# A change to a kernel

A Trainium2 kernel in raw Bass. Each change is traced through the code before it is run; then its result is given, and at the end why.

## The inputs

From the reference program:

~~~python
D_MODEL = 1024
BATCH = 1
SEQ = 512
DEPTH = 1
N_HEADS_A = D_MODEL // 128
HEAD_DIM_A = 64
A_QK_WIDTH = N_HEADS_A * 2 * HEAD_DIM_A
A_V_WIDTH = N_HEADS_A * 2 * HEAD_DIM_A
N_HEADS_B = D_MODEL // 128
DK_B = 128
DV_B = 128
B_QK_WIDTH = N_HEADS_B * DK_B
B_V_WIDTH = N_HEADS_B * DV_B
CONV_B = 4
CHUNK_B = 64
N_BRANCH = 2
D_FF = ((8 * D_MODEL // 3 + 127) // 128) * 128
CONV_FF = 3
D_PLE = 256
N_BUCKETS = 32
MAX_DISTANCE = 128
Q_BLOCK = 128
EPS = 1e-6
NEG_INF = -1e30
SPLITS = (A_QK_WIDTH, A_QK_WIDTH, A_V_WIDTH, B_QK_WIDTH, B_QK_WIDTH, B_V_WIDTH, B_V_WIDTH, N_HEADS_B, N_HEADS_B, N_BRANCH * D_MODEL)
D_IN = sum(SPLITS)
kernel_name = "hybrid_diffattn_gdn_convffn_block"
_drawn_inputs = setup_inputs
def setup_inputs(seed: int = 0) -> dict:
    key = jax.random.key(seed)
    ks = jax.random.split(key, 26)
    f32 = jnp.float32
    nrm = lambda k, shape, s: jax.random.normal(k, shape, f32) * s
    gain = lambda k, shape: 1.0 + 0.02 * jax.random.normal(k, shape, f32)
    dt = jnp.exp(jax.random.uniform(ks[10], (DEPTH, N_HEADS_B), f32, math.log(1e-3), math.log(1e-1)))
    return {
        "x": nrm(ks[0], (BATCH, SEQ, D_MODEL), 1.0),
        "p": nrm(ks[1], (DEPTH, BATCH, SEQ, D_PLE), 1.0),
        "w_in": nrm(ks[2], (DEPTH, D_MODEL, D_IN), D_MODEL ** -0.5),
        "attn_norm": gain(ks[3], (DEPTH, D_MODEL)),
        "qnorm_a": gain(ks[4], (DEPTH, HEAD_DIM_A)),
        "knorm_a": gain(ks[5], (DEPTH, HEAD_DIM_A)),
        "lam_a": nrm(ks[6], (DEPTH, 4, HEAD_DIM_A), 0.1),
        "subln_a": gain(ks[7], (DEPTH, 2 * HEAD_DIM_A)),
        "rel_bias": nrm(ks[8], (N_BUCKETS, N_HEADS_A), 0.3),
        "conv_b": nrm(ks[9], (DEPTH, CONV_B, 2 * B_QK_WIDTH + B_V_WIDTH), CONV_B ** -0.5),
        "a_log_b": jnp.log(jax.random.uniform(ks[11], (DEPTH, N_HEADS_B), f32, 1.0, 16.0)),
        "dt_bias_b": dt + jnp.log(-jnp.expm1(-dt)),
        "onorm_b": gain(ks[12], (DEPTH, DV_B)),
        "w_br_a": nrm(ks[13], (DEPTH, A_V_WIDTH, D_MODEL), A_V_WIDTH ** -0.5),
        "w_br_b": nrm(ks[14], (DEPTH, B_V_WIDTH, D_MODEL), B_V_WIDTH ** -0.5),
        "w_out": nrm(ks[15], (DEPTH, D_MODEL, D_MODEL), D_MODEL ** -0.5),
        "ffn_norm": gain(ks[16], (DEPTH, D_MODEL)),
        "w_up": nrm(ks[17], (DEPTH, D_MODEL, 2 * D_FF), D_MODEL ** -0.5),
        "conv_ff": nrm(ks[18], (DEPTH, CONV_FF, 2 * D_FF), CONV_FF ** -0.5),
        "conv_ff_bias": nrm(ks[19], (DEPTH, 2 * D_FF), 0.01),
        "w_down": nrm(ks[20], (DEPTH, D_FF, D_MODEL), D_FF ** -0.5),
        "ple_norm": gain(ks[21], (DEPTH, D_MODEL)),
        "w_ple_gate": nrm(ks[22], (DEPTH, D_MODEL, D_MODEL), D_MODEL ** -0.5),
        "w_ple_proj": nrm(ks[23], (DEPTH, D_PLE, D_MODEL), D_PLE ** -0.5),
    }
def setup_inputs(seed=0):
    import zlib
    import numpy as np
    out = dict(_drawn_inputs(seed))
    spreads = {}
    factors = {'attn_norm': 3.555,
     'qnorm_a': 7.974,
     'knorm_a': 6.906,
     'subln_a': 52.531,
     'onorm_b': 42.52,
     'ffn_norm': 12.279,
     'conv_ff_bias': 24.311,
     'ple_norm': 200.0,
     'rel_bias': 4.738,
     'p': 8.0,
     'w_ple_gate': 8.0,
     'w_ple_proj': 8.0}
    for name, (base, spread) in spreads.items():
        noise = np.random.default_rng([zlib.crc32(name.encode()), seed]).standard_normal(out[name].shape)
        drawn = base * np.exp(spread * noise) if base else spread * noise
        out[name] = __import__('jax').numpy.asarray(drawn.astype(out[name].dtype))
    for name, factor in factors.items():
        out[name] = (out[name] * factor).astype(out[name].dtype)
    return out
~~~

## The kernel

This version passes the check below. Parts that the changes do not touch are left out, as marked.

~~~python
import math
from contextlib import ExitStack
import numpy as np
import concourse.bass as bass
from concourse import mybir
F32 = mybir.dt.float32
F32R = mybir.dt.float32r
ALU = mybir.AluOpType
ACT = mybir.ActivationFunctionType
AX_X = mybir.AxisListType.X
P = 128
T = 512
NT = T // P
D = 1024
KD = D // P
H = 8
# ... lines 17 to 21 left out
PLE = 256
KP = PLE // P
# ... lines 24 to 26 left out
COLS = {"qa": 0, "ka": D, "va": 2 * D, "qb": 3 * D, "kb": 4 * D, "vb": 5 * D, "zb": 6 * D,
# ... lines 28 to 31 left out
PA_ATTN, PA_FFN, PA_PLE, PA_CONV, PA_QN, PA_KN, PA_SUB, PA_ON = 0, 8, 16, 24, 120, 121, 122, 123
# ... lines 33 to 59 left out
        self.number = number
        self.slot = slot
        self.arrival = arrival
        self.bank = bank
        self.uses = uses
class Segment:
    def __init__(self, stream, turns, slots, banks):
        self.first, self.turns, self.slots, self.banks = stream.count, turns, slots, banks
        self.slot0, self.bank0 = dict(stream.slot), dict(stream.bank)
        stream.count += turns * len(slots)
        for s in slots:
            stream.slot[s] = stream.slot.get(s, 0) + turns
        for b in banks:
            stream.bank[b] = stream.bank.get(b, 0) + turns
    def at(self, n, turn=0):
        turn, n = turn + n // len(self.slots), n % len(self.slots)
        s, b = self.slots[n], self.banks[n]
        return Chunk(turn * len(self.slots) + (self.first + n), s,
                     turn * self.slots.count(s) + (self.slot0.get(s, 0) + self.slots[:n].count(s) + 1),
                     b, turn * self.banks.count(b) + (self.bank0.get(b, 0) + self.banks[:n].count(b)))
# ... lines 80 to 84 left out
class Stream:
    def __init__(self):
        self.count, self.slot, self.bank = 0, {}, {3: 1}
        self.ba = Segment(self, 1, [0], [0])
        self.first = Segment(self, 1, [1, 2, 3], [1, 0, 2])
        self.lead = Segment(self, 1, [0, 1, 2, 3, 0, 1], [1, 0, 2, 1, 2, 0])
        self.heads = Segment(self, H - 2, [2, 3, 0, 1, 2, 0, 1], [1, 0, 2, 1, 0, 2, 1])
# ... lines 92 to 98 stand in the diff
        for name, n in FFN_ORDER:
            if name == "up":
# ... lines 101 to 108 left out
def build(nc, x, p, w_in, attn_norm, qnorm_a, knorm_a, lam_a, subln_a, rel_bias, conv_b, a_log_b,
          dt_bias_b, onorm_b, w_br_a, w_br_b, w_out, ffn_norm, w_up, conv_ff, conv_ff_bias, w_down,
          ple_norm, w_ple_gate, w_ple_proj, consts, out):
    stream = Stream()
    ctx = ExitStack()
    with ctx:
        def sb(name, shape, dt=F32, stack=ctx):
            return stack.enter_context(nc.sbuf_tensor(name, shape, dt))
        sems = {}
        def sem(name):
            if name not in sems:
                sems[name] = ctx.enter_context(nc.semaphore(name))
            return sems[name]
# ... lines 122 to 124 left out
        hn_hi = sb("hn_hi", [P, KD, T], F32R)
        hn_lo = sb("hn_lo", [P, KD, T], F32R)
        sq = sb("sq", [P, C_HOT * P])
        pt = sb("pt", [P, 3 * P])
        sm = sb("sm", [P, 64])
        def const(n):
            return sq[:, n * P:(n + 1) * P]
        ident, flip, cum, half, ones, mask = map(const, range(6))
        room = ExitStack()
        mx_hi = sb("mx_hi", [P, KD, T], F32R, room)
        mx_lo = sb("mx_lo", [P, KD, T], F32R, room)
# ... lines 136 to 142 left out
        o_a = sb("o_a", [P, H, T])
# ... lines 144 to 154 stand in the diff
        prow = sb("prow", [P, 3, P], F32, first)
# ... lines 156 to 166 left out
        qb, kb, vb, zb = (sb(n, [P, T], F32, ws) for n in ("qb", "kb", "vb", "zb"))
# ... lines 168 to 180 left out
        ws = ExitStack()
        oa_hi, oa_lo, ob_hi, ob_lo = (
            sb(n, [P, H, T], F32R, ws) for n in ("oa_hi", "oa_lo", "ob_hi", "ob_lo"))
        x_back = sb("x_back", [P, NT, D], F32, ws)
        sg = [sb(f"sg{n}", [P, T], F32, ws) for n in range(2)]
        ws.close()
        ws = ExitStack()
# ... lines 188 to 197 left out
        yT = [sb(f"yT{n}", [P, T], F32, late) for n in range(2)]
        late.close()
        ws.close()
        bank = [ctx.enter_context(nc.psum_tensor(f"bank{b}", [P, T], F32)) for b in range(8)]
        def tiles(b):
            return bank[b][:, :].rearrange("p (t c) -> p t c", c=P)
        dram_line = nc.dram_tensor("bias_line", (H, LINE), F32, kind="Internal").ap()
        w_in0, w_up0, w_down0, gate0, proj0 = w_in[0], w_up[0], w_down[0], w_ple_gate[0], w_ple_proj[0]
        bra0, brb0, wout0 = w_br_a[0], w_br_b[0], w_out[0]
# ... lines 207 to 214 left out
        def dyn(t, i):
            return t[:, bass.ds(i, 1), :].rearrange("p a t -> p (a t)")
# ... lines 217 to 219 left out
        high_ready, low_ready, product_ready = sem("w_high"), sem("w_low"), sem("product")
        bank_free = [sem(f"bank_read{b}") for b in range(4)]
        block = ctx.enter_context(nc.Block())
        @block.sync
        def _(sp):
            def load(c, w, col0, k=KD, row0=0):
                if not isinstance(c.number, int):
                    split = sp.to_reg(c.number - 2)
                    sp.wait_ge(sem("consts_in"), 16)
                    sp.wait_ge(low_ready, split)
                elif c.number > 2:
                    sp.wait_ge(low_ready, c.number - 2)
                src = w[row0:row0 + k * P, bass.ds(col0, P)].rearrange("(k p) n -> p k n", p=P)
                sp.dma_start(raw[c.slot][:, 0:k, :], src).then_inc(arrived[c.slot], 16)
            for t in range(NT):
                sp.dma_start(x_tok[:, t, :], x[0, t * P:(t + 1) * P, :]).then_inc(sem(f"x_in{t}"), 16)
                if t == 0:
                    sp.dma_start(sq[:, :], consts[:, 0:C_HOT * P]).then_inc(sem("consts_in"), 16)
# ... lines 238 to 248 left out
            for plane, row, src in rows:
                sp.dma_start(prow[row:row + src.shape[0], plane, :], src).then_inc(sem("params_in"), 16)
            for half_ in range(2):
                for row, src in ((PA_QN, qnorm_a), (PA_KN, knorm_a)):
                    sp.dma_start(prow[row:row + 1, 0, half_ * 64:half_ * 64 + 64], src).then_inc(sem("params_in"), 16)
            sp.dma_start(hot[:, :], consts[0:33, C_HOT * P:]).then_inc(sem("small_in"), 16)
            sp.dma_start(tab[0:32, :], rel_bias).then_inc(sem("small_in"), 16)
            sp.dma_start(lamr[:, :, :], lam_a[0].partition_broadcast(P)).then_inc(sem("small_in"), 16)
            sp.dma_start(alog[:, :], a_log_b[0].partition_broadcast(P)).then_inc(sem("small_in"), 16)
            sp.dma_start(dtb[:, :], dt_bias_b[0].partition_broadcast(P)).then_inc(sem("small_in"), 16)
# ... lines 259 to 263 left out
            sp.wait_ge(sem("line_ready"), 1)
            sp.dma_start(dram_line, line[:, :]).then_inc(sem("line_out"), 16)
            sp.wait_ge(sem("line_out"), 16)
            skew = bass.AP(tensor=dram_line.tensor, offset=0, ap=[[1, P], [LINE, H], [1, 256]])
            sp.dma_start(slope[:, :, :], skew).then_inc(sem("slope_in"), 16)
            for n, name in enumerate(LEAD[3:]):
                load(stream.lead.at(3 + n), w_in0, COLS[name] + (AHEAD[name] - 1) * P)
            with sp.Fori(0, H - 2) as h:
                for n, name in enumerate(TURN):
                    load(stream.heads.at(n, h), w_in0, h * P + (COLS[name] + AHEAD[name] * P))
# ... lines 274 to 284 stand in the diff
            with sp.Fori(0, KD // 4) as n:
                for q in range(4):
                    load(stream.out.at(q, n), wout0, n * (4 * P) + q * P)
            for name, part in FFN_ORDER:
                if name == "up":
# ... lines 290 to 293 left out
                    if part == 0:
                        sp.wait_ge(product_ready, stream.up[0].first)
                        sp.dma_start(p_tok[:, :, :], p[0, 0].rearrange("(t q) c -> q t c", q=P)).then_inc(sem("p_in"), 16)
# ... lines 297 to 308 left out
            with sp.Fori(0, KD) as n:
                sp.wait_ge(sem("y_ready"), n + 1)
                sp.dma_start(out[0, :, bass.ds(n * P, P)].rearrange("(t p) c -> p t c", p=P),
                             y_tok[:, :, bass.ds(n * P, P)]).then_inc(sem("stored"), 16)
            sp.wait_ge(sem("stored"), 16 * KD)
        @block.gpsimd
        def _(pool):
            def split(c, k=KD):
                pool.wait_ge(high_ready, c.number + 1)
                pool.tensor_tensor(wlo[c.slot][:, 0:k, :], raw[c.slot][:, 0:k, :],
                                   whi[c.slot][:, 0:k, :].bitcast(F32), ALU.subtract).then_inc(low_ready, 1)
            def both(c):
                if isinstance(c.number, int):
                    come, multiplied = c.arrival * 16, c.number - 2
                else:
                    come, multiplied = pool.to_reg(c.arrival * 16), pool.to_reg(c.number - 2)
                    pool.wait_ge(sem("consts_in"), 16)
                pool.wait_ge(arrived[c.slot], come)
                pool.wait_ge(product_ready, multiplied)
                pool.tensor_copy(whi[c.slot][:, :, :], raw[c.slot][:, :, :]).then_inc(high_ready, 1)
                split(c)
# ... lines 330 to 333 left out
            with pool.Fori(0, H - 2) as h:
                for n in range(7):
                    both(stream.heads.at(n, h))
# ... lines 337 to 349 stand in the diff
                else:
                    segments.append((stream.down[part], [FFN_PARTS[part]] * 4))
            segments.append((stream.ple, [KD, KP] * 2))
            for seg, ks in segments:
                with pool.Fori(0, seg.turns) as n:
                    for q in range(4):
                        split(seg.at(q, n), ks[q])
        @block.tensor
# ... lines 358 to 369 stand in the diff
                                       start=(i == 0 and n == 0), stop=last)
                    if i < k - 1:
                        yield
                if more is not None:
                    mm = more(acc)
                mm.then_inc(product_ready, 1)
                yield
            def run(*gens):
                for g in gens:
                    for _ in g:
                        pass
            class Fill:
                def __init__(self, *gens):
                    self.gens = list(gens)
                def step(self, n=1):
                    for _ in range(n):
                        while self.gens:
                            try:
                                next(self.gens[0])
                                break
                            except StopIteration:
                                self.gens.pop(0)
# ... lines 392 to 400 left out
            pe.transpose(bank[7][:, 2 * P:2 * P + 88], prow[0:88, 2, :], ident[0:88, 0:88]).then_inc(sem("params_T"), 1)
            pe.matmul(bank[6][0:H, 0:LINE], tab[:, :], hot[:, :], start=True, stop=True).then_inc(sem("line_mm"), 1)
# ... lines 403 to 430 left out
            def qk_sum(h, n, c):
                pe.wait_ge(sem("a_sq"), h * 2 + (n + 1))
                pe.matmul(bank[c.bank][:, :], half, sqr[n][:, :], start=True, stop=True).then_inc(sem("a_sum"), 1)
            def v_turn(h):
                pe.wait_ge(sem("va_raw"), h + 1)
                pe.wait_ge(sem("oa_done"), h + 1)
# ... lines 437 to 441 left out
            pe.wait_ge(sem("bias_ready"), H // 2)
            def scores(h, i):
                if i == 0:
                    pe.wait_ge(sem("qka_ready"), h * 2 + 3)
                    if not isinstance(h, int) or h > 0:
                        pe.wait_ge(sem("b_r"), h * 2)
# ... lines 448 to 466 left out
            def b_sum(h, n):
# ... lines 468 to 479 stand in the diff
                    for t in range(NT):
# ... lines 481 to 487 left out
                    pe.wait_ge(sem("ob_done"), h + 1)
# ... lines 489 to 495 stand in the diff
                if delta:
# ... lines 497 to 500 left out
                if attention:
# ... lines 502 to 517 stand in the diff
                        pe.wait_ge(sem("xi"), h * 5 + n)
# ... lines 519 to 527 stand in the diff
                        if n < 5:
                            for t in range(NT):
                                mm = pe.matmul(tiles(5)[:, t, :], xt[:, t, :], ui[:, t, :], start=True, stop=True)
                            mm.then_inc(sem("level_v"), 1)
# ... lines 532 to 538 stand in the diff
                        scores(a, n // 2 + 1)
                    if n == 2 and more_a:
                        qk_sum(h + 2, 1, at("ka"))
                if delta:
                    pe.wait_ge(sem("xt"), h * 6 + 6)
                    for t in range(NT):
                        mm = pe.matmul(tiles(5)[:, t, :], kbe[:, t, :], xt[:, t, :], start=True, stop=True)
                    mm.then_inc(sem("w_mm"), 1)
# ... lines 547 to 553 stand in the diff
                for c in range(NC):
                    t, r = c // 2, slice(64 * (c % 2), 64 * (c % 2) + 64)
                    cs = slice(c * CH, (c + 1) * CH)
                    if delta:
# ... lines 558 to 560 left out
                        pe.matmul(bank[5][r, 0:P], wt_[:, t, r], state[:, :], start=True, stop=True).then_inc(sem("ws"), 1)
# ... lines 562 to 584 left out
                    mm.then_inc(sem("g_rows"), 1)
                    b_sum(a, 1)
# ... lines 587 to 593 stand in the diff
                return lambda name: seg.at(names.index(name), h)
            turn(-1, place(stream.lead, LEAD), fill_of(stream.lead, LEAD), delta=False)
# ... lines 596 to 613 stand in the diff
                pe.matmul(bank[4][:, :], ones, (sqn, (s0, tn))[stage][c % 2][:, :], start=(c == 0),
                          stop=(c == KD - 1)).then_inc(sem("n_sum"), 1)
# ... lines 616 to 627 left out
            for name, part in FFN_ORDER:
                first_k, k = 8 * FFN_HALF[part], FFN_PARTS[part]
                if name == "up":
# ... lines 631 to 633 left out
                    if part == 0:
                        pe.wait_ge(sem("p_in"), 16)
                        for c in range(KP):
# ... lines 637 to 643 stand in the diff
                        with pe.Fori(0, KD // 4) as n:
                            for q in range(4):
                                run(gemm(stream.down[part].at(q, n), fa_hi, fa_lo, k, first_k))
                    else:
                        for n in range(KD):
                            run(gemm(stream.down[part].at(n), fa_hi, fa_lo, k, first_k))
                            if n > 0:
# ... lines 651 to 656 stand in the diff
                    mm = pe.transpose(tiles(5)[:, t, :], yT[q][:, t * P:(t + 1) * P], ident)
# ... lines 658 to 670 left out
        def _(act):
            for name in ("a_exp",):
                act.sem_inc(sem(name), 1)
            def done(ins, name, value):
                ins.then_inc(sem(name) if isinstance(name, str) else name, 1)
                act.wait_ge(sem(name) if isinstance(name, str) else name, value)
# ... lines 677 to 679 left out
            def high(c):
                act.wait_ge(arrived[c.slot], c.arrival * 16)
                if not isinstance(c.number, int) or c.number > 2:
                    act.wait_ge(product_ready, c.number - 2)
                done(nc.scalar.activation(whi[c.slot][:, :, :], raw[c.slot][:, :, :], ACT.Copy), high_ready, c.number + 1)
# ... lines 685 to 696 left out
            for c in range(KD):
                act.wait_ge(sem("x_T"), c + 1)
                done(nc.scalar.activation(hn_hi[:, c, :], bank[3 + c % 2][:, :], ACT.Copy,
                                          scale=pt[:, PA_ATTN + c:PA_ATTN + c + 1]), "h_high", c + 1)
            def prep_qk(h, n, c):
                dst = (qa_raw, ka_raw)[n]
                act.wait_ge(product_ready, c.number + 1)
                act.wait_ge(sem("qka_ready"), h * 2 + 1)
# ... lines 705 to 711 left out
            def prep_v(h, c):
                act.wait_ge(product_ready, c.number + 1)
                done(nc.scalar.activation(va_raw[:, :], bank[c.bank][:, :], ACT.Copy), bank_free[c.bank], c.uses + 1)
                act.sem_inc(sem("va_raw"), 1)
# ... lines 716 to 739 left out
            def softmax(h, i):
# ... lines 741 to 743 left out
                for j in range(2):
                    done(nc.scalar.activation(pr[j][:, 0:w], bank[3 + j][:, 0:w], ACT.Exp,
                                              bias=ast[:, 2 + j:3 + j], accum_out=ast[:, 4 + j:5 + j]),
                         "a_exp", h * 8 + (2 * i + j + 1) + 1)
            def keep_w(h, i):
                act.wait_ge(sem("a_turned"), h * 4 + (i + 1) + 1)
                done(nc.scalar.activation(wT[:, 0:i + 1, i * P:(i + 1) * P], tiles(3)[:, 0:i + 1, :], ACT.Copy),
                     "a_wT", h * 4 + (i + 1))
# ... lines 752 to 762 left out
            def turn(h, at, delta=True, attention=True, more_a=True):
                a = h + 1
# ... lines 765 to 770 stand in the diff
                    prep_qk(h + 2, 0, at("qa"))
                if attention:
# ... lines 773 to 779 left out
                for n in range(1, 6):
                    if delta:
                        act.wait_ge(sem("level_u"), h * 5 + n)
                        done(nc.scalar.activation(ui[:, :, :], tiles(7), ACT.Copy), "ui", h * 5 + n)
# ... lines 784 to 789 stand in the diff
                            act.wait_ge(sem("vb_ready"), h + 1)
                            act.wait_ge(sem("ob_done"), h + 1)
                            done(nc.scalar.activation(zb[:, :], bank[c.bank][:, :], ACT.Copy), "zb_raw", h + 1)
# ... lines 793 to 800 stand in the diff
                        if more_a:
                            prep_r(h + 2, 1, at("ka"))
                    if n == 4 and attention:
# ... lines 804 to 812 stand in the diff
                    act.wait_ge(sem("a_out"), a + 1)
# ... lines 814 to 828 left out
                if more_a:
                    prep_v(h + 2, at("va"))
# ... lines 831 to 836 stand in the diff
            def place(seg, names, h=0):
                return lambda name: seg.at(names.index(name), h)
            turn(-1, place(stream.lead, LEAD), delta=False)
            with act.Fori(0, H - 2) as h:
                turn(h, place(stream.heads, TURN, h))
# ... lines 842 to 859 stand in the diff
                src = bank[c.bank][:, :]
                done(nc.scalar.activation(x1[:, n, :], src, ACT.Copy), "x1_ready", n + 1)
# ... lines 862 to 865 left out
                if n == 0:
                    act.wait_ge(product_ready, stream.out.first)
                done(nc.scalar.activation(sqn[n % 2][:, :], src, ACT.Square), bank_free[c.bank], c.uses + 1)
                act.sem_inc(sem("n_sq"), 1)
# ... lines 870 to 874 left out
            for name, part in FFN_ORDER:
                if name == "up":
                    seg = stream.up[part]
# ... lines 878 to 902 left out
                ple_turn(n, 4)
# ... lines 904 to 911 stand in the diff
                ins.then_inc(sem(name) if isinstance(name, str) else name, 1)
                dve.wait_ge(sem(name) if isinstance(name, str) else name, value)
            def link(ins):
                links[2] += 1
                ins.then_inc(sem("vector_step"), 1)
                dve.wait_ge(sem("vector_step"), links[0] + links[2])
            def section():
                links[0], links[2] = links[0] + links[2], 0
            def loop(turns, body):
                section()
                base = links[0]
                per = count_links(body)
                with dve.Fori(0, turns) as i:
                    links[0], links[2] = i * per + base, 0
                    body(i)
                assert links[2] == per, (links, per)
                links[0], links[2] = base + per * turns, 0
# ... lines 929 to 956 left out
            dve.wait_ge(product_ready, c.number + 1)
            link(V.tensor_copy(ba_sb[:, :], bank[c.bank][0:16, :]))
            done(V.tensor_copy(ba_sb[:, 0:1], ba_sb[:, 0:1]), "ba_copied", 1)
            dve.sem_inc(bank_free[c.bank], 1)
# ... lines 961 to 1009 left out
            def conv(h, n, c):
# ... lines 1011 to 1020 left out
                def end():
                    done(V.scalar_tensor_tensor(out=y[:, 3:], in0=src[:, 0:T - 3], scalar=tap(0),
                                                in1=y[:, 3:], op0=ALU.mult, op1=ALU.add), bank_free[c.bank], c.uses + 1)
                    dve.sem_inc(sem("b_conv"), 1)
# ... lines 1025 to 1032 left out
            def steps(*lists):
# ... lines 1034 to 1042 left out
            def head_start(h):
                for n, scale in ((0, P ** -0.5), (1, 1.0)):
                    dve.wait_ge(sem("b_r"), h * 2 + (n + 1))
# ... lines 1046 to 1049 left out
                for t in range(NT):
                    ins = V.scalar_tensor_tensor(out=dec[:, t, :], in0=tiles(7)[:, t, :],
# ... lines 1052 to 1055 left out
                    else:
                        done(ins, "g_rows_read", h + 1)
                        dve.sem_inc(sem("dec_arg"), 1)
            def turn(h, at, vb_at, delta=True, attention=True, more_a=True):
# ... lines 1060 to 1072 left out
                if delta:
                    done(V.tensor_tensor(xt[:, :, :], ident.unsqueeze(1).to_broadcast([P, NT, P]), ct[0][:, :, :],
                                         ALU.subtract), "xt", h * 6 + 1)
                    make_ct(h, 1)
# ... lines 1077 to 1082 stand in the diff
                if attention:
                    maxima(a, 1)
                if delta:
# ... lines 1086 to 1089 left out
                    dve.wait_ge(sem("vb_T"), h + 1)
# ... lines 1091 to 1096 left out
                for n in range(1, 6):
# ... lines 1098 to 1109 left out
                    if n == 4 and delta:
                        dve.wait_ge(sem("b_sigmoid"), h * 4 + 4)
# ... lines 1112 to 1117 stand in the diff
                if delta:
# ... lines 1119 to 1121 left out
                for c in range(NC):
                    t, r = c // 2, slice(64 * (c % 2), 64 * (c % 2) + 64)
                    if delta:
                        dve.wait_ge(sem("ws"), h * 8 + (c + 1))
# ... lines 1126 to 1128 left out
                    if delta:
                        dve.wait_ge(sem("kv"), h * 8 + (c + 1))
                        last = 64 * (c % 2) + 63
# ... lines 1132 to 1149 left out
                    head_start(a)
# ... lines 1151 to 1156 stand in the diff
                         "g_cols", h * 2 + (n + 1))
                return [lambda: one(0, gcol, G_CUM), lambda: one(1, bcol, G_BETA)]
# ... lines 1159 to 1167 left out
            LINKS = {head_turn: 48}
# ... lines 1169 to 1189 stand in the diff
                                            in1=hn_hi[:, c, :].bitcast(F32), op0=ALU.mult, op1=ALU.subtract),
# ... lines 1191 to 1194 left out
            def up_turn(part):
                def body(n):
                    for pair in range(2):
                        f = n * 2 + (FFN_FIRST[part] + pair)
                        for q, u in ((0, u0), (1, u1)):
# ... lines 1200 to 1203 left out
                            dve.wait_ge(product_ready, c.number + 1)
# ... lines 1205 to 1209 left out
                            if q == 0:
                                dve.sem_inc(sem("u_conv"), 1)
# ... lines 1212 to 1221 left out
            for name, part in FFN_ORDER:
                if name == "up":
                    if part == 2:
                        dve.wait_ge(product_ready, stream.up[2].first)
# ... lines 1226 to 1231 left out
                else:
                    def down_turn(n, part=part, downs=downs):
                        for q in range(4):
                            c = stream.down[part].at(q, n)
                            dve.wait_ge(product_ready, c.number + 1)
                            k = n * 4 + q
                            link(V.tensor_tensor(dyn(x1, k), dyn(x1, k), bank[c.bank][:, :], ALU.add))
                            dve.sem_inc(bank_free[c.bank], 1)
                            dve.sem_inc(sem("x2_done"), 1)
# ... lines 1241 to 1243 left out
                    else:
                        for k in range(KD):
                            c = stream.down[part].at(k)
                            dve.wait_ge(product_ready, c.number + 1)
# ... lines 1248 to 1267 left out
                dve.wait_ge(sem("gate"), k + 1)
                dve.wait_ge(product_ready, c.number + 1)
                done(V.tensor_tensor(y[:, :], yg[:, :], bank[c.bank][:, :], ALU.mult), bank_free[c.bank], c.uses + 1)
                done(V.tensor_tensor(y[:, :], y[:, :], dyn(x1, k), ALU.add), "yT", k + 2)
# ... lines 1272 to 1298 left out
~~~

## The check

Each version is built for the chip and then run in the instruction-level simulator with its race detector on. The run must end, and the outputs must be finite and agree with the reference within bounds. A version can fail by a data race, a semaphore race, a deadlock, NaN or inf, wrong values, a read of memory that it has not written, or a refusal by the build. The simulator fills memory that was never written with NaN and refuses most reads of bytes that still belong to an earlier tile.

## Change 1, to the kernel above

~~~diff
--- before.py
+++ after.py
@@ -92,7 +92,8 @@
         self.late = Segment(self, 1, [2, 3, 0, 1], [0, 1, 2, 0])
         self.last = Segment(self, 1, [2], [2])
         slots, four = [3, 0, 1, 2], [0, 1, 2, 3]
-        self.mix = Segment(self, KD, slots, four)
+        self.mix_a = Segment(self, KD // 2, slots, four)
+        self.mix_b = Segment(self, KD // 2, slots, four)
         self.out = Segment(self, KD // 4, slots, four)
         self.up = [None] * 3
         self.down = [None] * 3
@@ -144,11 +145,11 @@
         o_b = sb("o_b", [P, H, T])
         ws = ExitStack()
         bias = sb("bias", [P, H, 256], F32, ws)
-        gates = sb("gates", [P, 12, NT, H], F32, ws)
         qa_raw, ka_raw, va_raw, qa, ka, va = (
             sb(n, [P, T], F32, ws) for n in ("qa_raw", "ka_raw", "va_raw", "qa", "ka", "va"))
         pr = [sb(f"pr{j}", [P, T], F32, ws) for j in range(2)]
         wT = sb("wT", [P, NT, T], F32, ws)
+        gates = sb("gates", [P, 12, NT, H], F32, ws)
         sqr = [sb(f"sqr{n}", [P, T], F32, ws) for n in range(2)]
         first = ExitStack()
         x_tok = sb("x_tok", [P, NT, D], F32, first)
@@ -274,11 +275,12 @@
             for n, name in enumerate(LATE):
                 load(stream.late.at(n), w_in0, COLS[name] + (H - 2 + AHEAD[name]) * P)
             load(stream.last.at(0), w_in0, COLS["zb"] + (H - 1) * P)
-            with sp.Fori(0, KD) as n:
-                load(stream.mix.at(0, n), w_in0, n * P + COLS["g0"])
-                load(stream.mix.at(1, n), w_in0, n * P + COLS["g1"])
-                load(stream.mix.at(2, n), bra0, n * P)
-                load(stream.mix.at(3, n), brb0, n * P)
+            for seg, gate, branch in ((stream.mix_a, COLS["g0"], bra0), (stream.mix_b, COLS["g1"], brb0)):
+                with sp.Fori(0, KD // 2) as n:
+                    for q in range(2):
+                        load(seg.at(q, n), w_in0, n * (2 * P) + (gate + q * P))
+                    for q in range(2):
+                        load(seg.at(2 + q, n), branch, n * (2 * P) + q * P)
             sp.wait_ge(sem("ob_done"), H + 1)
             for t in range(NT):
                 sp.dma_start(x_back[:, t, :], x[0, t * P:(t + 1) * P, :]).then_inc(sem("x_back_in"), 16)
@@ -337,13 +339,12 @@
             for n in range(4):
                 both(stream.late.at(n))
             both(stream.last.at(0))
-            for n in range(3):
-                both(stream.mix.at(n))
-            split(stream.mix.at(3))
-            with pool.Fori(1, KD) as n:
-                for q in range(4):
-                    split(stream.mix.at(q, n))
-            segments = [(stream.out, [KD] * 4)]
+            for n in range(8 + 3):
+                both(stream.mix_a.at(n))
+            split(stream.mix_a.at(8 + 3))
+            for n in range(12, 16):
+                split(stream.mix_a.at(n))
+            segments = [(stream.mix_b, [KD] * 4), (stream.out, [KD] * 4)]
             for name, part in FFN_ORDER:
                 if name == "up":
                     segments.append((stream.up[part], [KD] * 4))
@@ -358,12 +359,14 @@
         def _(pe):
             for name in ("a_turned", "a_scores",):
                 pe.sem_inc(sem(name), 1)
-            def gemm(c, x_hi, x_lo, k=KD, x0=0, more=None, signal=True):
+            def gemm(c, x_hi, x_lo, k=KD, x0=0, more=None, ready=None):
                 pe.wait_ge(low_ready, c.number + 1)
                 if not isinstance(c.uses, int) or c.uses > 0:
                     pe.wait_ge(bank_free[c.bank], c.uses)
                 acc = bank[c.bank][:, :]
                 for i in range(k):
+                    if ready is not None:
+                        pe.wait_ge(sem("o_split"), ready + i + 1)
                     for n, (w, xx) in enumerate(((whi, x_hi), (whi, x_lo), (wlo, x_hi))):
                         last = i == k - 1 and n == 2
                         mm = pe.matmul(acc, w[c.slot][:, i, :], xx[:, x0 + i, :],
@@ -468,12 +471,12 @@
                 pe.wait_ge(sem("b_sq"), h * 2 + (n + 1))
                 pe.wait_ge(sem("oa_done"), h + 2)
                 pe.matmul(bank[3 + n][:, :], ones, sqb[n][:, :], start=True, stop=True).then_inc(sem("b_sum"), 1)
-            def turn(h, at, fill, delta=True, attention=True, more_a=True):
+            def turn(h, at, fill, delta=True, attention=True, more_a=True, steps=(4, 6, 5, 2, 2, 2)):
                 a = h + 1
                 f = Fill(*fill)
                 if attention:
                     scores(a, 0)
-                f.step(F_[0])
+                f.step(steps[0])
                 if delta:
                     pe.wait_ge(sem("qkb_ready"), h * 2 + 2)
                     pe.wait_ge(sem("g_rows_read"), h + 1)
@@ -489,7 +492,7 @@
                     for t in range(NT):
                         mm = pe.transpose(tiles(5)[:, t, :], bcol[:, t, :], ident)
                     mm.then_inc(sem("b_rows"), 1)
-                f.step(F_[1])
+                f.step(steps[1])
                 if attention:
                     turn_w(a, 0)
                 f.step(1)
@@ -502,16 +505,12 @@
                     scores(a, 1)
                 if more_a:
                     qk_sum(h + 2, 0, at("qa"))
-                f.step(F_[2])
+                f.step(steps[2])
                 if delta:
                     pe.wait_ge(sem("qk_read"), h + 1)
                     for t in range(NT):
                         mm = pe.transpose(tiles(6)[:, t, :], kb[:, t * P:(t + 1) * P], ident)
                     mm.then_inc(sem("kb_T"), 1)
-                    pe.wait_ge(sem("vb_ready"), h + 1)
-                    for t in range(NT):
-                        mm = pe.transpose(tiles(5)[:, t, :], vb[:, t * P:(t + 1) * P], ident)
-                    mm.then_inc(sem("vb_T"), 1)
                 for n in range(1, 6):
                     if delta:
                         pe.wait_ge(sem("ct"), h * 6 + (n + 1))
@@ -519,9 +518,13 @@
                         for t in range(NT):
                             mm = pe.matmul(tiles(7)[:, t, :], ct[n % 2][:, t, :], xi[:, t, :], start=True, stop=True)
                         mm.then_inc(sem("level_u"), 1)
-                    f.step(F_[3])
+                    f.step(steps[3])
                     if delta:
                         if n == 1:
+                            pe.wait_ge(sem("vb_ready"), h + 1)
+                            for t in range(NT):
+                                mm = pe.transpose(tiles(5)[:, t, :], vb[:, t * P:(t + 1) * P], ident)
+                            mm.then_inc(sem("vb_T"), 1)
                             pe.wait_ge(sem("turned_read"), h + 1)
                         pe.wait_ge(sem("ui"), h * 5 + n)
                         pe.wait_ge(sem("xt"), h * 6 + n)
@@ -532,7 +535,7 @@
                         for t in range(NT):
                             mm = pe.matmul(tiles(6)[:, t, :], ui[:, t, :], xt[:, t, :], start=True, stop=True)
                         mm.then_inc(sem("level_vt"), 1)
-                    f.step(F_[4])
+                    f.step(steps[4])
                     if n in (2, 4) and attention:
                         turn_w(a, n // 2)
                         f.step(1)
@@ -547,7 +550,7 @@
                     for t in range(NT):
                         mm = pe.matmul(tiles(7)[:, t, :], xt[:, t, :], vbt[:, t, :], start=True, stop=True)
                     mm.then_inc(sem("u_mm"), 1)
-                f.step(F_[5])
+                f.step(steps[5])
                 if attention:
                     turn_w(a, 3)
                     v_turn(a)
@@ -587,7 +590,6 @@
                 if delta:
                     pe.wait_ge(sem("ob_sq"), h + 1)
                     pe.matmul(bank[5][:, :], ones, sqo[:, :], start=True, stop=True).then_inc(sem("ob_sum"), 1)
-            F_ = (4, 6, 5, 2, 2, 2)
             def fill_of(seg, names, h=0):
                 return [gemm(seg.at(n, h), hn_hi, hn_lo) for n in range(len(names))]
             def place(seg, names, h=0):
@@ -596,18 +598,24 @@
             with pe.Fori(0, H - 2) as h:
                 turn(h, place(stream.heads, TURN, h), fill_of(stream.heads, TURN, h))
             turn(H - 2, place(stream.late, LATE), fill_of(stream.late, LATE), more_a=False)
-            turn(H - 1, None, [gemm(c, hn_hi, hn_lo) for c in (stream.last.at(0), stream.mix.at(0), stream.mix.at(1))],
-                 attention=False, more_a=False)
-            pe.wait_ge(sem("o_split"), 1)
-            run(gemm(stream.mix.at(2), oa_hi, oa_lo))
-            pe.wait_ge(sem("o_split"), 2)
-            run(gemm(stream.mix.at(3), ob_hi, ob_lo))
-            with pe.Fori(1, KD) as n:
-                run(gemm(stream.mix.at(0, n), hn_hi, hn_lo))
-                run(gemm(stream.mix.at(1, n), hn_hi, hn_lo))
-                run(gemm(stream.mix.at(2, n), oa_hi, oa_lo))
-                run(gemm(stream.mix.at(3, n), ob_hi, ob_lo))
-            pe.wait_ge(sem("mix_sum"), KD + 1)
+            pe.wait_ge(sem("b_r"), H * 2)
+            fill = [gemm(stream.last.at(0), hn_hi, hn_lo)]
+            for n in range(2):
+                fill += [gemm(stream.mix_a.at(q, n), hn_hi, hn_lo) for q in range(2)]
+                fill += [gemm(stream.mix_a.at(2 + q, n), oa_hi, oa_lo, ready=0 if n + q == 0 else None)
+                         for q in range(2)]
+            turn(H - 1, None, fill, attention=False, more_a=False, steps=(4, 8, 6, 3, 3, 4))
+            def mix(seg, n, hi, lo, ready=None):
+                for q in range(2):
+                    run(gemm(seg.at(q, n), hn_hi, hn_lo))
+                for q in range(2):
+                    run(gemm(seg.at(2 + q, n), hi, lo, ready=ready if q == 0 else None))
+            with pe.Fori(2, KD // 2) as n:
+                mix(stream.mix_a, n, oa_hi, oa_lo)
+            mix(stream.mix_b, 0, ob_hi, ob_lo, ready=H)
+            with pe.Fori(1, KD // 2) as n:
+                mix(stream.mix_b, n, ob_hi, ob_lo)
+            pe.wait_ge(sem("gb_used"), KD + 2)
             pe.wait_ge(sem("x_back_in"), 16 * NT)
             def norm_sum(stage, c):
                 pe.wait_ge(sem("n_sq"), stage * KD + c + 1)
@@ -637,7 +645,6 @@
                             for t in range(NT):
                                 mm = pe.transpose(tiles(5 + c)[:, t, :], p_tok[:, t, c * P:(c + 1) * P], ident)
                             mm.then_inc(sem("p_T"), 1)
-                        pe.wait_ge(sem("p_split"), KP)
                 else:
                     pe.wait_ge(sem("fa_lo"), FFN_FIRST[part] + k)
                     if part < 2:
@@ -651,6 +658,7 @@
                                 norm_sum(1, n - 1)
             norm_sum(1, KD - 1)
             pe.wait_ge(sem("n_split"), 2 * KD)
+            pe.wait_ge(sem("p_split"), KP)
             def turn_y(c, q):
                 pe.wait_ge(sem("yT"), c + 2)
                 for t in range(NT):
@@ -765,6 +773,10 @@
                 if delta:
                     act.wait_ge(sem("dec_arg"), h + 1)
                     done(nc.scalar.activation(dec[:, :, :], dec[:, :, :], ACT.Exp), "dec", h + 1)
+                if not attention:
+                    act.wait_ge(sem("oa_done"), H + 1)
+                    for k in range(H):
+                        done(nc.scalar.activation(oa_hi[:, k, :], o_a[:, k, :], ACT.Copy), "o_high", k + 1)
                 if attention:
                     softmax(a, 0)
                 if more_a:
@@ -784,6 +796,8 @@
                     if n == 1 and more_a:
                         prep_qk(h + 2, 1, at("ka"))
                     if n == 2:
+                        if attention:
+                            keep_w(a, 1)
                         if delta:
                             c = at("zb")
                             act.wait_ge(product_ready, c.number + 1)
@@ -793,8 +807,6 @@
                             done(nc.scalar.activation(silu[:, :], bank[c.bank][:, :], ACT.Exp, scale=-1.0),
                                  bank_free[c.bank], c.uses + 1)
                             finish_sigmoid(h, 3)
-                        if attention:
-                            keep_w(a, 1)
                     if n == 3:
                         if attention:
                             softmax(a, 2)
@@ -804,9 +816,14 @@
                         keep_w(a, 2)
                     if n == 5 and attention:
                         softmax(a, 3)
+                    if n in (1, 3) and not attention:
+                        gate_a(n // 2)
                 if delta:
                     act.wait_ge(sem("w_mm"), h + 1)
                     done(nc.scalar.activation(wt_[:, :, :], tiles(5), ACT.Copy), "w_copied", h + 1)
+                if not attention:
+                    gate_a(2)
+                    gate_a(3)
                 if attention:
                     keep_w(a, 3)
                     v_copy(a)
@@ -831,6 +848,14 @@
                 if delta:
                     act.wait_ge(sem("ob_sum"), h + 1)
                     rsqrt(sqo[:, :], bank[5][:, :], 1.0 / P, ("ob_sum_read", "ob_r"), h + 1)
+            def gate_a(n):
+                c, g = stream.mix_a.at(n % 2, n // 2), sqr[n % 2][:, :]
+                act.wait_ge(product_ready, c.number + 1)
+                if n >= 2:
+                    act.wait_ge(sem("ga_used"), n - 1)
+                done(nc.scalar.activation(g, bank[c.bank][:, :], ACT.Exp, scale=-1.0), bank_free[c.bank], c.uses + 1)
+                done(nc.scalar.activation(g, g, ACT.Ln, bias=sm[:, 29:30]), "ga_log", n + 1)
+                done(nc.scalar.activation(g, g, ACT.Exp, scale=-1.0), "ga_made", n + 1)
             def b_r(h, n):
                 act.wait_ge(sem("b_sum"), h * 2 + (n + 1))
                 rsqrt(sqb[n][:, :], bank[3 + n][:, :], 1.0, ("b_ln", "b_r"), h * 2 + (n + 1))
@@ -842,18 +867,24 @@
             turn(H - 2, place(stream.late, LATE), more_a=False)
             turn(H - 1, place(stream.last, LAST), attention=False, more_a=False)
             act.wait_ge(sem("ob_done"), H + 1)
-            done(nc.scalar.activation(oa_hi[:, :, :], o_a[:, :, :], ACT.Copy), "o_high", 1)
-            done(nc.scalar.activation(ob_hi[:, :, :], o_b[:, :, :], ACT.Copy), "o_high", 2)
-            act.wait_ge(low_ready, stream.mix.at(3).number)
-            with act.Fori(0, KD) as n:
+            for k in range(H):
+                done(nc.scalar.activation(ob_hi[:, k, :], o_b[:, k, :], ACT.Copy), "o_high", H + k + 1)
+            act.wait_ge(low_ready, stream.mix_a.at(3, 2).number)
+            def mix(seg, n, made, used, ahead):
                 for q in range(2):
-                    c = stream.mix.at(q, n)
+                    c = seg.at(q, n)
                     act.wait_ge(product_ready, c.number + 1)
-                    act.wait_ge(sem("mix_sum"), n + 1)
+                    act.wait_ge(sem(used), n * 2 + (q - 1 + ahead))
                     done(nc.scalar.activation(sg[q][:, :], bank[c.bank][:, :], ACT.Sigmoid), bank_free[c.bank], c.uses + 1)
-                    high(stream.mix.at(q + 3, n))
+                    act.sem_inc(sem(made), 1)
+                    high(seg.at(q + 3, n))
                 for q in range(2, 4):
-                    high(stream.mix.at(q + 3, n))
+                    high(seg.at(q + 3, n))
+            with act.Fori(2, KD // 2) as n:
+                mix(stream.mix_a, n, "ga_made", "ga_used", 0)
+            act.wait_ge(sem("ga_used"), KD)
+            with act.Fori(0, KD // 2) as n:
+                mix(stream.mix_b, n, "gb_made", "gb_used", 2)
             for n in range(KD):
                 c = stream.out.at(n % 4, n // 4)
                 act.wait_ge(product_ready, c.number + 1)
@@ -904,8 +935,9 @@
             ple_turn(KD // 2 - 1, 1)
         @block.vector
         def _(dve):
-            for name in ("ob_done", "qka_ready", "oa_done", "mix_sum", "yT",):
+            for name in ("ob_done", "qka_ready", "oa_done", "yT"):
                 dve.sem_inc(sem(name), 1)
+            dve.sem_inc(sem("gb_used"), 2)
             dve.sem_inc(bank_free[3], 1)
             links = [0, 0, 0]
             def done(ins, name, value):
@@ -1077,6 +1109,9 @@
                     dve.wait_ge(sem("qk"), h + 1)
                     done(V.tensor_tensor(flat(at_), bank[6][:, :], flat(dec), ALU.mult), "qk_read", h + 1)
                     steps(conv(h, 2, vb_at))
+                if not attention:
+                    low_a(range(4))
+                if delta:
                     dve.wait_ge(sem("c1"), h + 1)
                     done(V.tensor_tensor(xi[:, :, :], ident.unsqueeze(1).to_broadcast([P, NT, P]), tiles(7),
                                          ALU.subtract), "xi", h * 5 + 1)
@@ -1112,6 +1147,11 @@
                         link(V.tensor_tensor(zb[:, :], zb[:, :], silu[:, :], ALU.mult))
                     if n == 4 and more_a:
                         prep(h + 2, 0)
+                    if not attention:
+                        if n in (1, 2):
+                            low_a(range(2 * n + 2, 2 * n + 4))
+                        if n in (4, 5):
+                            mix_a(n - 4, stream.mix_a.at(2 + n - 4), sqr[n - 4])
                     if n == 2 and not delta:
                         for _ in range(4):
                             side.pop(0)()
@@ -1151,6 +1191,16 @@
                 if delta:
                     dve.wait_ge(sem("ob_r"), h + 1)
                     done(V.tensor_tensor(dyn(o_b, h), dyn(o_b, h), sqo[:, :], ALU.mult), "ob_done", h + 2)
+            def low_a(chunks):
+                for k in chunks:
+                    dve.wait_ge(sem("o_high"), k + 1)
+                    done(V.tensor_tensor(oa_lo[:, k, :], o_a[:, k, :], oa_hi[:, k, :].bitcast(F32), ALU.subtract),
+                         "o_split", k + 1)
+            def mix_a(n, c, gate):
+                dve.wait_ge(sem("ga_made"), n + 1)
+                dve.wait_ge(product_ready, c.number + 1)
+                done(V.tensor_tensor(dyn(o_a, n), gate[:, :], bank[c.bank][:, :], ALU.mult), bank_free[c.bank], c.uses + 1)
+                dve.sem_inc(sem("ga_used"), 1)
             def g_steps(h):
                 def one(n, dst, g):
                     done(V.tensor_scalar(dst[:, :, :], gcols(g, h).to_broadcast([P, NT, P]), 1.0, None, ALU.mult),
@@ -1169,21 +1219,29 @@
             loop(H - 2, head_turn)
             turn(H - 2, place(stream.late, LATE), stream.heads.at(TURN.index("vb"), H - 3), more_a=False)
             turn(H - 1, None, stream.late.at(3), attention=False, more_a=False)
-            for n, (hi, lo, o) in enumerate(((oa_hi, oa_lo, o_a), (ob_hi, ob_lo, o_b))):
-                dve.wait_ge(sem("o_high"), n + 1)
-                done(V.tensor_tensor(lo[:, :, :], o[:, :, :], hi[:, :, :].bitcast(F32), ALU.subtract), "o_split", n + 1)
-            def mix_turn(n):
+            mix_a(2, stream.mix_a.at(2, 1), sqr[0])
+            mix_a(3, stream.mix_a.at(3, 1), sqr[1])
+            for k in range(H):
+                dve.wait_ge(sem("o_high"), H + k + 1)
+                done(V.tensor_tensor(ob_lo[:, k, :], o_b[:, k, :], ob_hi[:, k, :].bitcast(F32), ALU.subtract),
+                     "o_split", H + k + 1)
+            def mix_a_turn(n):
                 for q in range(2):
-                    c = stream.mix.at(2 + q, n)
+                    mix_a(n * 2 + (4 + q), stream.mix_a.at(2 + q, n + 2), sg[q])
+            LINKS[mix_a_turn] = 0
+            loop(KD // 2 - 2, mix_a_turn)
+            def mix_b_turn(n):
+                for q in range(2):
+                    c, k = stream.mix_b.at(2 + q, n), n * 2 + q
+                    dve.wait_ge(sem("gb_made"), n * 2 + (q + 1))
                     dve.wait_ge(product_ready, c.number + 1)
-                    dve.wait_ge(bank_free[q], stream.mix.at(q, n).uses + 1)
                     done(V.tensor_tensor(sg[q][:, :], sg[q][:, :], bank[c.bank][:, :], ALU.mult), bank_free[c.bank], c.uses + 1)
-                link(V.tensor_tensor(sg[0][:, :], sg[0][:, :], sg[1][:, :], ALU.add))
-                link(V.tensor_scalar(dyn(mx_hi, n), sg[0][:, :], 1.0, None, ALU.mult))
-                link(V.tensor_tensor(dyn(mx_lo, n), sg[0][:, :], dyn(mx_hi, n).bitcast(F32), ALU.subtract))
-                dve.sem_inc(sem("mix_sum"), 1)
-            LINKS[mix_turn] = 3
-            loop(KD, mix_turn)
+                    link(V.tensor_tensor(sg[q][:, :], sg[q][:, :], dyn(o_a, k), ALU.add))
+                    link(V.tensor_scalar(dyn(mx_hi, k), sg[q][:, :], 1.0, None, ALU.mult))
+                    link(V.tensor_tensor(dyn(mx_lo, k), sg[q][:, :], dyn(mx_hi, k).bitcast(F32), ALU.subtract))
+                    dve.sem_inc(sem("gb_used"), 1)
+            LINKS[mix_b_turn] = 6
+            loop(KD // 2, mix_b_turn)
             def low(stage, c, gain):
                 dve.wait_ge(sem("n_high"), stage * KD + c + 1)
                 done(V.scalar_tensor_tensor(out=hn_lo[:, c, :], in0=x1[:, c, :], scalar=pt[:, gain + c:gain + c + 1],
~~~

### Trace

1. The diff, in order.
 - Stream: `mix` (KD turns) becomes `mix_a` and `mix_b`, KD//2 turns each; slots [3,0,1,2], banks [0,1,2,3].
 - Allocation: `gates` moves from after `bias` to after `wT`.
 - SP: loads two gate chunks, then two branch chunks, for each turn.
 - Pool: `both` for mix_a chunks 0..10, `split` for 11..15; `mix_b` joins the segments.
 - PE: `gemm` gets `ready` (o_split per k); `steps` replaces `F_`; the vb transpose moves into n == 1; two mix_a turns fill turn H-1; loops over the rest; `gb_used` replaces `mix_sum`; the `p_split` wait moves.
 - ACT: `oa_hi` is written in eight pieces inside turn H-1; `keep_w(a, 1)` moves before the zb work; `gate_a` writes `sqr`; `ob_hi` comes in pieces; `mix` runs in loops.
 - DVE: `low_a`, `mix_a`, `mix_a_turn`, `mix_b_turn`; `o_a` becomes the place of the gated A branch.

2. Stream counts. One mix_a turn is 4 chunks, so mix_a is 16 and mix_b is 16, the same 32 as before. Pool does 11 `both`, one `split(11)` and splits 12..15, which is 16. ACT starts `high` at `mix_a.at(3, 2)`, index 11, which matches `split(11)`. At n=2 it makes 11,12,13,14 and at n=3 it makes 15,16,17,18. Index 16 is `seg.at(4, 3)`, turn 4 of mix_a; slots and banks repeat and the counters carry on, so it equals mix_b chunk 0. The last mix_b trip runs into `out` by three chunks, as the old loop did with the same slot list. The chunk accounting closes.

3. Bank 3. Does mix_a chunk 3 meet the b_sum use of bank 3? `pe.wait_ge(sem("b_r"), H * 2)` stands before the fill, so ACT's reads of banks 3 and 4 for head H-1 have ended. `{3: 1}` pairs with the initial `dve.sem_inc(bank_free[3], 1)`. This closes.

4. Can the fill block PE in turn H-1? `last` takes 8 steps, and the chunks of mix_a turn 0 end at steps 16, 24, 32 and 40. The printed steps give 4+8+1+6 = 19 before the levels; n=1 reaches 25, the first step of the A branch, which needs o_split 1. DVE runs `low_a(range(4))` before its c1 wait. At n=2 PE reaches 28 (o_split 4) and then 31 (o_split 7); the last comes after level_vt 2 has been issued, and DVE's n=2 body gives 7 and 8. At n=4 the count is 43, so chunk 3 (step 40) is done for DVE's `mix_a(1, ...)` at n=5. Extra steps in the left-out part of the chunk loop cannot be counted, so whether `gate_a(3)` (step 56) always gets its product is not decided by printed lines; nothing printed shows a cycle.

5. The early `oa_hi` write. Bytes per partition from the start of `ws`: bias 8*256*4 = 8192; six [P, T] tiles 12288, to 20480; pr 4096, to 24576; wT 8192, to 32768; gates 12*4*8*4 = 1536, to 34304; sqr[0] 34304 to 36352; sqr[1] 36352 to 38400. The second `ws` opens with oa_hi 0 to 16384 and oa_lo 16384 to 32768. Does writing them in turn H-1 hit live data? They cover exactly bias, q/k/v, pr and wT. ACT waits `oa_done` H+1, the end of the attention of head H-1, and that turn has no attention. The gates stay clear of them because of the move. No clash appears here.

6. The next tile, `ob_hi`, lies at 32768 to 49152. Piece k is 2048 bytes: piece 0 is 32768 to 34816, piece 1 ends at 36864, piece 2 at 38912. So piece 0 overlaps gates and the first 512 bytes of sqr[0]; piece 1 overlaps sqr[0] and sqr[1]; piece 2 overlaps sqr[1]. Formerly sqr was dead by then. Now `gate_a` writes `sqr[n % 2]`, and DVE reads it in `mix_a(2, stream.mix_a.at(2, 1), sqr[0])` and `mix_a(3, ..., sqr[1])`. Who orders those reads before ACT's ob_hi writes?

7. DVE program order: the end of turn H-1 is `done(... "ob_done", h + 2)`, value 8+1 = 9 = H+1 with the initial increment. Only after that do `mix_a(2)` and `mix_a(3)` run; each ends in `dve.sem_inc(sem("ga_used"), 1)`, giving 3 and 4. ACT order: `gate_a(2)` waits ga_used 1, `gate_a(3)` waits ga_used 2, then the turn ends, then `act.wait_ge(sem("ob_done"), H + 1)`, then the activation into `ob_hi[:, 0, :]`. The first ACT wait on ga_used 3 is in `mix` at n=2, q=0 (2*2 + 0 - 1 + 0 = 3), after all eight ob_hi pieces. ob_done 9 comes before the DVE reads, not after them. The ob_hi activations wait only on themselves through `o_high`.

8. Could another path carry the order? PE does not help: ACT waits on no product of mix_b before writing ob_hi. If ACT is first, sqr[0] holds ob_hi values and the gate is wrong; if both run, the bytes are read and written together. The engines are independent processors ordered by semaphores alone, as the Trainium skill's big picture states, and it names unsynced concurrent access to the same memory as a hazard. The overlap rests on the second `ws` starting where the first did; the close is in lines left out, but the placement of gates just past 32768 fits that reading.

9. Remaining places. `mix_a(0)` overwrites `o_a[:, 0, :]` at n=4, after `low_a(range(6, 8))` at n=2 and after all o_high waits: ordered. `sg` reuse: gate k waits ga_used k-1, which means the gate two before is consumed. In mix_b, `gb_used` starts at 2 and the wait is k+1, so gate k-2 is used. The link count of 6 in mix_b_turn is three links times two. The PE end wait KD+2 = 10 equals 2 plus 8. `x_back` and `sg`, at 65536 and 81920, are written after ob_done H+1. The moved `p_split` wait still precedes the PLE gemms.

10. Weighing. Counts and rings agree. What stands out is ACT's write of ob_hi pieces 0 to 2 against DVE's reads of sqr[0] and sqr[1] in `mix_a(2)` and `mix_a(3)`, with no increment between them on any schedule. A race detector should report it before the values are compared; wrong values would be the second form. The hidden fill steps leave a smaller chance of a hang. The forecast is a data race.

Verdict before the run: it fails with a data race (chance of passing: 10 in 100).

### Result

The version deadlocked.

~~~text
DeadlockException: Deadlock detected!
simulate(): machine quiescent with 9 timeline(s) still parked — deadlock:
  Core 0: PE waits for ACT, ACT waits for PE.
  The program has branches, so an instruction said to be still to come may never run.
  Core 0: PE is stuck at I-2471 (EventSemaphore, just before kernel.py:372): bank_read2 (Sem109) is 16 and must be >= 17. ACT I-5057 (Activation, kernel.py:807) would add 1, but comes 4 instructions after I-5050, where ACT is stuck; 15 more instructions would add to it.
  Core 0: ACT is stuck at I-5050 (Activation, kernel.py:795): level_u (Sem167) is 36 and must be >= 37. PE I-2480 (Matmult, kernel.py:519) would add 1, but comes 8 instructions after I-2471, where PE is stuck; 3 more instructions would add to it.
  Core 0: DVE is stuck at I-7131 (TensorTensor, kernel.py:1137): level_v (Sem173) is 29 and must be >= 30. PE I-2498 (Matmult, kernel.py:533) would add 1, but comes 22 instructions after I-2471, where PE is stuck; 2 more instructions would add to it.
  Core 0: PL is stuck at I-827 (TensorCopy, kernel.py:330): product (Sem106) is 59 and must be >= 60. PE I-2524 (Matmult, kernel.py:372) would add 1, but comes 43 instructions after I-2471, where PE is stuck; 61 more instructions would add to it.
  Core 0: SP is stuck at I-8507 (FusedRegOps, just before kernel.py:234): w_low (Sem105) is 6
~~~

## Trying a fix

In turn H-1 PE needs `bank_read2` at 17. `product` is 59, so `last`, `mix_a` 0 and 1 (24 steps) are done and chunk 2 is starting. Printed steps reach it too early: 4+8+1+6 = 19, then 3+3 at n=1 make 25. ACT frees bank 2 from `zb` only at n=2, after `level_u` 37, which PE issues later. The entry 6 in `steps` sets this off. A repair must hold step 25 until `level_u` 37 is issued; 5 does so without moving ACT's work. `gate_a(3)` must still get step 56, so the last entry becomes 8, and draining `fill` covers steps left uncounted. Separately, `ob_hi` likely covers `sqr` while `mix_a(2)` and `mix_a(3)` read it; `ga_used` 4 must come first.

~~~diff
--- before.py
+++ after.py
@@ -605,5 +605,6 @@
                 fill += [gemm(stream.mix_a.at(2 + q, n), oa_hi, oa_lo, ready=0 if n + q == 0 else None)
                          for q in range(2)]
-            turn(H - 1, None, fill, attention=False, more_a=False, steps=(4, 8, 6, 3, 3, 4))
+            turn(H - 1, None, fill, attention=False, more_a=False, steps=(4, 8, 5, 3, 3, 8))
+            run(*fill)
             def mix(seg, n, hi, lo, ready=None):
                 for q in range(2):
@@ -868,4 +869,5 @@
             turn(H - 1, place(stream.last, LAST), attention=False, more_a=False)
             act.wait_ge(sem("ob_done"), H + 1)
+            act.wait_ge(sem("ga_used"), 4)
             for k in range(H):
                 done(nc.scalar.activation(ob_hi[:, k, :], o_b[:, k, :], ACT.Copy), "o_high", H + k + 1)
~~~

Before `level_u` 37 the fill now ends at step 24, so ACT can read `zb` and free bank 2. The fill reaches 48 before `w_mm` and 56 before the chunk loop, which feeds `gate_a(2)` and `gate_a(3)`. The new `ga_used` wait needs chunks 6 and 7, which need nothing from `ob_hi`. The remaining risk is an overlap or wait in left-out lines, such as live data under the early `oa_hi`. A pass is the likelier outcome. Chance of passing: 77 in 100.

The patched version passed the check.

The run confirms that the cycle is gone and the kernel ends without a reported race; the patched version was not run on a chip. The patch cures the deadlock. Holding step 25 back is not the only repair, as "must" suggests: releasing bank 2 before the wait for `level_u` 37 would break the same cycle. The entry 8 and `run(*fill)` rest on a guess at left-out steps, and no run shows either was needed. The `ga_used` wait, not tested alone, also holds back `ob_hi` pieces 3 to 7, which start at 38912, past `sqr`. Chunk 2 loses its step at n == 1.

## Why change 1 failed

The deciding rule is the code's: each engine meets its waits in program order, so PE cannot issue a later level while a fill step is parked. The Trainium skill's TensorE page keeps matmuls in program order and makes ACT a strict FIFO, so a chip would hang too. In the first passing kernel the turn's fill ended with chunks 0 and 1, step 24, and chunk 2 ran after the turn.

The second fault has its own rule: a semaphore value that DVE raises before a read does not order that read before ACT's write. `ob_done` comes before `mix_a(2, ...)` and `mix_a(3, ...)`, while `ga_used` 4 comes after both.

The trace in hindsight. Step 4 went wrong. It asked whether the fill can block PE, reached "25, the first step of the A branch, which needs o_split 1", and tested only `o_split`. The wait printed above it in `gemm`, `pe.wait_ge(bank_free[c.bank], c.uses)`, was never applied to chunk 2. Step 3 had checked only bank 3. "nothing printed shows a cycle" was therefore false, and step 10 ranked the race above a hang that comes earlier. Step 10 also laid the chance of a hang to hidden fill steps, while the printed steps alone reach step 25 before `level_u` 37.

The race of steps 6 to 8 follows from the printed waits, if the second `ws` starts at the first one's base. No run reported it: the deadlock came first, and the patched version already has the wait on `ga_used`.

To carry over. When more chunks are interleaved into a turn that shares a ring of PSUM banks, find the step at which each new chunk first claims its bank, and check that the engine releasing that bank does not first wait on work that PE issues after that step.
